# A change to a kernel

A Trainium2 kernel in raw Bass. Each change is traced through the code before it is run; then its result is given, and at the end why.

## The inputs

From the reference program:

~~~python
D_MODEL = 2048
BATCH = 1
SEQ = 256
DEPTH = 1
DEC_BATCH = 8
DEC_SEQ = 4
PAST_LEN = 2048
PAGE_SIZE = 128
N_META = 16
D_CONV = D_MODEL
CONV_W = 3
GLA_HEADS = 4
GLA_DK = D_MODEL // 2 // GLA_HEADS
GLA_DV = D_MODEL // GLA_HEADS
GLA_HK = GLA_HEADS * GLA_DK
GLA_HV = GLA_HEADS * GLA_DV
GATE_RANK = 16
GATE_NORM = 16.0
CHUNK = 64
D_FF = 4 * D_MODEL
ALPHA = (2 * DEPTH) ** 0.25
BETA = (8 * DEPTH) ** -0.25
EPS = 1e-5
SPLITS = (D_CONV, D_CONV, D_CONV, GLA_HK, GLA_HK, GLA_HV, GLA_HV, GATE_RANK, D_MODEL, D_MODEL)
D_IN_PROJ = D_CONV * 3 + GLA_HK * 2 + GLA_HV * 2 + GATE_RANK + D_MODEL * 2
kernel_name = 'gated_conv_gla_hybrid_step'
_drawn_inputs = setup_inputs
def setup_inputs(seed: int = 0) -> dict:
    key = jax.random.key(seed)
    ks = jax.random.split(key, 20)
    f32 = jnp.float32
    n = lambda k, shape, s: jax.random.normal(k, shape, f32) * s
    return {
        'x_prompt': n(ks[0], (BATCH, SEQ, D_MODEL), 1.0),
        'x_sample': n(ks[1], (DEC_BATCH, DEC_SEQ, D_MODEL), 1.0),
        'state_conv': n(ks[2], (DEPTH, DEC_BATCH, CONV_W - 1, D_CONV), 1.0),
        'state_gla': n(ks[3], (DEPTH, DEC_BATCH, GLA_HEADS, GLA_DK, GLA_DV), 1.0),
        'meta': n(ks[4], (N_META, D_MODEL), 1.0),
        'ln_in_w': 1.0 + n(ks[5], (D_MODEL,), 0.02),
        'ln_in_b': n(ks[6], (D_MODEL,), 0.02),
        'w_in': n(ks[7], (DEPTH, D_MODEL, D_IN_PROJ), D_MODEL ** -0.5),
        'conv_w': n(ks[8], (DEPTH, CONV_W, D_CONV), CONV_W ** -0.5),
        'w_a2': n(ks[9], (DEPTH, GATE_RANK, GLA_HK), GATE_RANK ** -0.5),
        'b_a2': n(ks[10], (DEPTH, GLA_HK), 0.1),
        'gn_w': 1.0 + n(ks[11], (DEPTH, GLA_DV), 0.02),
        'w_o': n(ks[12], (DEPTH, D_MODEL, D_MODEL), BETA * D_MODEL ** -0.5),
        'ln1_w': 1.0 + n(ks[13], (DEPTH, D_MODEL), 0.02),
        'ln1_b': n(ks[14], (DEPTH, D_MODEL), 0.02),
        'w1': n(ks[15], (DEPTH, D_MODEL, D_FF), D_MODEL ** -0.5),
        'w2': n(ks[16], (DEPTH, D_FF, D_MODEL), BETA * D_FF ** -0.5),
        'ln2_w': 1.0 + n(ks[17], (DEPTH, D_MODEL), 0.02),
        'ln2_b': n(ks[18], (DEPTH, D_MODEL), 0.02),
    }
def setup_inputs(seed=0):
    import zlib
    import numpy as np
    out = dict(_drawn_inputs(seed))
    spreads = {}
    factors = {'gn_w': 8.0, 'ln1_b': 2.674, 'ln2_w': 2.819, 'ln2_b': 2.841}
    for name, (base, spread) in spreads.items():
        noise = np.random.default_rng([zlib.crc32(name.encode()), seed]).standard_normal(out[name].shape)
        drawn = base * np.exp(spread * noise) if base else spread * noise
        out[name] = __import__('jax').numpy.asarray(drawn.astype(out[name].dtype))
    for name, factor in factors.items():
        out[name] = (out[name] * factor).astype(out[name].dtype)
    return out
~~~

## The kernel

This version passes the check below. Parts that the changes do not touch are left out, as marked.

~~~python
from contextlib import ExitStack
import concourse.bass as bass
from concourse import mybir
F32 = mybir.dt.float32
F32R = mybir.dt.float32r
BF16 = mybir.dt.bfloat16
ALU = mybir.AluOpType
ACT = mybir.ActivationFunctionType
AX_X = mybir.AxisListType.X
P = 128
D = 2048
KT = D // P
META, SEQ = 16, 256
NSEQ, DSEQ = 8, 4
DEC = NSEQ * DSEQ
PROMPT = META + SEQ
T = PROMPT + DEC
N = T - META
HEADS, DK, DV = 4, 256, 512
DT = DK // P
RANK = 16
FF = 4 * D
CW = 3
EPS = 1e-5
ALPHA = 2.0 ** 0.25
GW = 512
NB = GW // P
UK = 2
UNITS = KT // UK
SLOTS = 4
# ... lines 31 to 34 left out
TT = 96
NTT = N // TT
# ... lines 37 to 39 left out
WG, WA, WGA, WGB = 5 * D, 6 * D, 6 * D + RANK, 7 * D + RANK
P_INW, P_INB, P_LW, P_LB, P_BA, P_GN, P_CW = 0, 16, 32, 48, 64, 72, 76
P_ALL = P_CW + CW * KT
LEVELS = [1, 2, 4, 8, 16, 32, 64]
USES = [
    ["z0", "lev_a0", "v0", "lev_b0", "o0", "o1", "o0T", "o1T", "tail"],
    ["z1", "lev_a1", "v1", "lev_b1", "s0", "d0", "d1", "d2", "s1", "d3", "d4", "d5", "s2", "d6", "d7"],
# ... lines 47 to 53 stand in the diff
          w_a2, b_a2, gn_w, w_o, ln1_w, ln1_b, w1, w2, ln2_w, ln2_b,
          y_prompt, y_sample, conv_prompt, gla_prompt, conv_sample, gla_sample):
    w_in, w_o, w1, w2 = w_in[0], w_o[0], w1[0], w2[0]
    with ExitStack() as ctx:
        scope = [ctx]
        def sb(name, shape, dt=F32):
            return scope[-1].enter_context(nc.sbuf_tensor(name, shape, dt))
        def sem(name):
            return ctx.enter_context(nc.semaphore(name))
# ... lines 63 to 65 left out
        x_hi = sb("x_hi", [P, KT, T], F32R)
        x_lo = sb("x_lo", [P, KT, T], F32R)
        mix = sb("mix", [P, KT, N])
        ident = sb("ident", [P, P])
        ones = sb("ones", [P, P])
        params = sb("params", [P, P_ALL])
# ... lines 72 to 77 stand in the diff
        stage = sb("stage", [P, NB, N])
        consts = ExitStack()
# ... lines 80 to 82 left out
        segmask = sb("segmask", [P, NSEQ])
        carry = sb("carry", [P, T], BF16)
        a1T = sb("a1T", [RANK, T])
        stT = sb("stT", [P, KT, NSEQ * 2])
        wa2 = sb("wa2", [RANK, HEADS * DK])
        q_dec = sb("q_dec", [P, DT, NSEQ + 2, 48])
        def phase(alloc):
            with ExitStack() as inner:
                scope.append(inner)
                got = alloc()
# ... lines 93 to 102 stand in the diff
                bT=sb("bT", [P, DT, T]), qh=sb("qh", [P, DT, CHUNK]), prod=sb("prod", [P, 4, CHUNK]),
                ktok=sb("ktok", [P, 2, DT, P]), kst=sb("kst", [P, DT, 96], F32R), vst=sb("vst", [P, NB, 96], F32R),
                V=sb("V", [P, NB, T]), F=sb("F", [P, NB, N]), kt2=sb("kt2", [16, DT, P]),
                kstk=sb("kstk", [96, DT, P]), kms=sb("kms", [96, 2, DT, P], F32R), tmpA=sb("tmpA", [P, CHUNK]),
                wa2h=sb("wa2h", [RANK, DK]),
# ... lines 108 to 126 left out
        bank = [ctx.enter_context(nc.psum_tensor(f"bank{n}", [P, 512], F32)) for n in range(NB)]
        gbank = [ctx.enter_context(nc.psum_tensor(f"gbank{n}", [P, 512], F32)) for n in range(4)]
# ... lines 129 to 133 left out
        bank_full = sem("bank_full")
        bank_free = [sem(f"bank_free{n}") for n in range(NB)]
        g_full = [sem(f"g_full{n}") for n in range(4)]
        g_free = [sem(f"g_free{n}") for n in range(4)]
        x_landed = [sem(f"x_landed{i}") for i in range(3)]
        prow_landed = sem("prow_landed")
        st_landed = sem("st_landed")
# ... lines 141 to 158 stand in the diff
        ln_ready = sem("ln_ready")
        b_ready = sem("b_ready")
# ... lines 161 to 185 left out
        s0_stored = [sem(f"s0_stored{s}") for s in range(S0_SLOTS)]
        s0_updated = sem("s0_updated")
        S_final = sem("S_final")
        S_stored = sem("S_stored")
        m_ready = sem("m_ready")
        tail_stored = sem("tail_stored")
# ... lines 192 to 209 left out
        nbias_step = sem("nbias_step")
        nbias_ready = sem("nbias_ready")
# ... lines 212 to 222 stand in the diff
            return BEFORE[k] + len(USES[k]) * h + USES[k].index(use)
# ... lines 224 to 232 stand in the diff
        def w1_group(b, j):
            return FF_G + 2 * NB * b + j
# ... lines 235 to 237 left out
        def alone(engine):
            engine.sem_inc(waits_alone, 1)
# ... lines 240 to 242 left out
        def split_hi(act, g, i, with_k=None):
            s = i % SLOTS
            act.wait_ge(raw_landed[s], landed(g, i))
            if with_k is not None:
                act.wait_ge(k_landed[s], 16 * (2 * with_k + 1 + i // SLOTS))
            if i >= SLOTS:
                act.wait_ge(units_used, (UNITS - 1) * g + i - SLOTS + 1)
            elif not (isinstance(g, int) and g == 0):
                if i < SLOTS - 1:
                    act.wait_ge(units_used, (UNITS - 1) * (g - 1) + i + SLOTS + 1)
                else:
                    act.wait_ge(bank_full, banks_full(g - 1, NB - 1))
            nc.scalar.activation(w_hi[:, s, :, :], raw[:, s, :, :], ACT.Copy).then_inc(hi_ready, 1)
# ... lines 256 to 260 left out
        def dense_group(pe, g, a_hi, a_lo, cols, operand=None, between=None):
            for i in range(UNITS):
# ... lines 263 to 266 left out
                for n in range(NB):
# ... lines 268 to 271 left out
                    for kk in range(UK):
                        kt = UK * i + kk
# ... lines 274 to 291 left out
        def transpose(out, in_, rows):
            return nc.tensor.transpose(out, in_, ident[0:rows, 0:rows])
        def row_transposes(pe, first, g):
            for n in range(NB):
                pe.wait_ge(bank_free[n], bank_frees(g))
# ... lines 297 to 304 left out
        def _(sp):
            sp.dma_start(xrow[0:META, 0, :], meta).then_inc(x_landed[0], 16)
            sp.dma_start(xrow[META:P, 0, :], x_prompt[0, 0:P - META, :]).then_inc(x_landed[0], 16)
# ... lines 308 to 313 stand in the diff
                alone(sp)
                sp.dma_start(raw[:, slot, :, :], src.rearrange("(k p) c -> p k c", p=P))\
# ... lines 316 to 319 left out
            with sp.Fori(0, HEADS) as h:
                for j, first in enumerate([CC, None, WV, CX, CB, WGA, WG, WGB]):
# ... lines 322 to 324 left out
                    for i in range(UNITS):
                        s, rows = i % SLOTS, slice(i * UK * P, (i + 1) * UK * P)
                        sp.wait_ge(lo_ready, UNITS * (HG * h + j) + i + 1)
# ... lines 328 to 338 left out
            for m, (t, c) in enumerate(PIECES):
                if (t, c) == POOL_PIECE:
                    sp.wait_ge(pool_piece_ready, 1)
                else:
                    sp.wait_ge(yb_ready, m + 1)
                a, e = t * TT, (t + 1) * TT
                n_prompt = min(e, SEQ) - a
                sp.dma_start(y_prompt[0, a:a + n_prompt, c], yrow[0:n_prompt, t, c]).then_inc(out_stored, 16)
# ... lines 347 to 349 left out
            sp.wait_ge(out_stored, 16 * 2 * (NTT + 1))
            for s in range(S0_SLOTS):
                sp.wait_ge(s0_stored[s], 1 + 16 * HEADS * len(range(s, NSEQ, S0_SLOTS)))
            sp.wait_ge(S_stored, 1 + 16 * HEADS)
            sp.wait_ge(tail_stored, 1 + 32 * HEADS)
        @block.tensor
        def _(pe):
            pe.wait_ge(ident_ready, 1)
            pe.wait_ge(prow_landed, 16 * 7)
            transpose(gbank[0][:, 0:P_ALL], prow[0:P_ALL, :], P_ALL).then_inc(g_full[0], 1)
            pe.wait_ge(st_landed, 16)
# ... lines 361 to 383 stand in the diff
                    out = gbank[k][0:w, m * w:(m + 1) * w]
# ... lines 385 to 389 left out
            def state_update(h, use, keys, vals):
                for d in range(DT):
                    pe.wait_ge(g_free[1 + d], g_available(h, 1 + d, use))
                    nc.tensor.matmul(gbank[1 + d][:, :], keys[:, d, :], vals, start=True, stop=True)\
                        .then_inc(g_full[1 + d], 1)
            def seq_read(h, i, first=False):
                s = i % S0_SLOTS
                pe.wait_ge(s0_landed[s], 16 * (len(range(s, NSEQ, S0_SLOTS)) * h + i // S0_SLOTS + 1))
# ... lines 398 to 400 left out
            def seq_write(h, i):
                pe.wait_ge(kms_ready, NSEQ * h + i + 1)
# ... lines 403 to 500 left out
            with pe.Fori(1, NB) as j:
                dense_group(pe, WO_G + j, f_hi, f_lo, MIX, mix_part,
                            between=lambda: row_transposes(pe, lambda t: G_END[t] + j - 1, WO_G + j - 1))
            row_transposes(pe, lambda t: G_END[t] + NB - 1, WO_G + NB - 1)
            for m, k in enumerate([3, 0]):
                pe.wait_ge(diag_ready, m + 1)
                pe.wait_ge(g_free[k], G_END[3] + 1 if k == 3 else G_END[0] + NB)
                for t in range(NTT):
                    last = nc.tensor.matmul(gbank[k][:, t * TT:(t + 1) * TT], ones[0:TT, :], diag[0:TT, m, t, :],
                                            start=True, stop=True)
                last.then_inc(g_full[k], 1)
            def up(b):
                with pe.Fori(0, NB) as j:
                    dense_group(pe, w1_group(b, j), x_hi, x_lo, OUT, lambda i: (x1_ready[i % 2], i // 2 + 1))
# ... lines 515 to 523 left out
            with pe.Fori(1, NB) as j:
                dense_group(pe, w2_group(LAST_B, j), f_hi, f_lo, MIX, down_part(LAST_B),
                            between=lambda: row_transposes(pe, lambda t: G_END[t] + used[t] + j - 1,
                                                           w2_group(LAST_B, j - 1)))
            row_transposes(pe, lambda t: G_END[t] + used[t] + NB - 1, END_G)
        @block.scalar
# ... lines 530 to 559 stand in the diff
                    nc.scalar.activation(dst(n), bank[n][:, 0:dst(n).shape[-1]], func,
                                         scale=(scale if n < DT else 1.0)).then_inc(bank_free[n], 1)
            def normalise(h, c, k, use, rows):
                act.wait_ge(g_full[k], g_filled(h, k, use))
                nc.scalar.activation(junk[0:rows, :], gbank[k][0:rows, :], ACT.Square,
                                     accum_out=ss[0:rows, c:c + 1]).then_inc(ss_ready, 1)
                act.wait_ge(rs_ready, 3 * h + c + 1)
                act.wait_ge(g_full[2], g_filled(h, 2, f"s{c}"))
                nc.scalar.activation(vtok[0:rows, c, :], gbank[k][0:rows, :], ACT.Copy,
                                     scale=rs[0:rows, c:c + 1]).then_inc(g_free[k], 1)
            def rows_back(h, k, use, w, skip, at):
                act.wait_ge(g_full[k], g_filled(h, k, use))
# ... lines 572 to 575 left out
            def exp_level(h, lv):
                act.wait_ge(dist_ready, 7 * h + lv + 1)
                nc.scalar.activation(lev[:, lv, :, :], lev[:, lv, :, :], ACT.Exp, scale=1.0 / 16).then_inc(exp_ready, 1)
            def store_state(h, i):
                s = i % S0_SLOTS
                act.wait_ge(g_free[2], g_emptied(h, 2, f"d{i}"))
                act.dma_start(gla_sample[0, i, bass.ds(h, 1), :, :].rearrange("o (d p) v -> p (o d) v", p=P),
                              S0[:, s, :, :]).then_inc(s0_stored[s], 16)
            with act.Fori(0, HEADS) as h:
                for j in range(HG):
                    g = HG * h + j
                    for i in range(SLOTS, UNITS):
# ... lines 588 to 590 left out
                        if j == 3 and i < 7:
                            lv = i - SLOTS
                            act.wait_ge(dist_ready, 7 * h + 4 + lv + 1)
                            nc.scalar.activation(lev[:, lv, :, 0:2 * CHUNK], lev[:, lv, :, 0:2 * CHUNK], ACT.Exp,
                                                 scale=1.0 / 16).then_inc(exp_ready, 1)
# ... lines 596 to 630 left out
                    if j == 0:
                        for d in range(DT):
                            act.wait_ge(g_full[d], g_filled(h, d, f"z{d}"))
                            nc.scalar.activation(lev[:, 2, d, :], gbank[d][:, 0:T], ACT.Identity,
                                                 bias=params[:, bass.ds(P_BA + DT * h + d, 1)]).then_inc(g_free[d], 1)
# ... lines 636 to 688 left out
            for i in range(UNITS):
                act.wait_ge(norm_ready, i + 1)
                for f in range(UK * i, UK * (i + 1)):
                    last = nc.scalar.activation(mix[:, f, :], mix[:, f, :], ACT.Identity,
                                                bias=params[:, P_LB + f:P_LB + f + 1],
                                                scale=params[:, P_LW + f:P_LW + f + 1])
# ... lines 695 to 731 left out
            for i in range(SLOTS, UNITS):
                split_hi(act, END_G, i)
# ... lines 734 to 737 left out
            nc.scalar.activation(yrow[0:TT, t, c], yrow[0:TT, t, c], ACT.Identity,
                                 bias=nbias[0:TT, t:t + 1], scale=rstd[0:TT, t:t + 1]).then_inc(yn_ready, 1)
# ... lines 740 to 745 stand in the diff
                nc.vector.memset(carry[:, c:c + 1], 0.0)
            nc.vector.memset(carry[:, PROMPT:T:DSEQ], 0.0)
            nc.vector.memset(q_dec[:, :, :, :], 0.0).then_inc(const_ready, 1)
            for i, rows in enumerate([P, P, T - 2 * P]):
                dve.wait_ge(x_landed[i], 16 if i == 1 else 32)
# ... lines 751 to 781 stand in the diff
                out, b = halves(lev[:, lv % 4, :, :], 0, hi, L), halves(bT, 0, hi, L)
                nb = hi // (2 * L)
                ref = b[:, :, :, L - 1:L].to_broadcast([P, DT, nb, 2 * L])
                nc.vector.tensor_tensor(out, b, ref, ALU.subtract).then_inc(dve_step, 1)
            def negative(lv, hi):
                x = lev[:, lv, :, 0:hi]
                return nc.vector.scalar_tensor_tensor(out=x, in0=x, scalar=-1.0, in1=x, op0=ALU.mult, op1=ALU.min)
            def levels_evac(h, k, use, w, n, msk, first):
                if not first or k > 0:
                    dve.wait_ge(sc1_ready, 5 * h + k + (0 if first else 3))
                dve.wait_ge(g_full[k], g_filled(h, k, use))
# ... lines 793 to 797 left out
                dve.wait_ge(g_free[k], g_emptied(h, k, use))
# ... lines 799 to 804 left out
            def seq_state(h, i):
                s = i % S0_SLOTS
                for d in range(DT):
                    dve.wait_ge(g_full[1 + d], g_filled(h, 1 + d, f"d{i}"))
                    nc.vector.scalar_tensor_tensor(out=S0[:, s, d, :], in0=S0[:, s, d, :],
                                                   scalar=ebl[:, d, 3 + i:4 + i], in1=gbank[1 + d][:, :],
                                                   op0=ALU.mult, op1=ALU.add).then_inc(g_free[1 + d], 1)
            def prompt_state(h, c):
                for d in range(DT):
                    dve.wait_ge(g_full[1 + d], g_filled(h, 1 + d, f"s{c}"))
                    if c == 0:
                        if d == 0:
                            dve.wait_ge(S_stored, 16 * h + 1)
                        nc.vector.tensor_copy(S[:, d, :], gbank[1 + d][:, :]).then_inc(g_free[1 + d], 1)
                    else:
# ... lines 820 to 826 stand in the diff
                def link(ins):
                    ins.then_inc(dve_step, 1)
                    step[0] += 1
                    dve.wait_ge(dve_step, STEP0 + HS * h + step[0])
                for j in range(HG):
                    g = HG * h + j
                    for i in range(SLOTS, UNITS):
                        split_lo(dve, g, i)
                        if j == 1:
# ... lines 836 to 838 left out
                            dve.wait_ge(dve_step, STEP0 + HS * h + step[0])
                            negative(lv, T).then_inc(dist_ready, 1)
                        if j == 3 and i < 7:
# ... lines 842 to 846 left out
                            dve.wait_ge(dve_step, STEP0 + HS * h + step[0])
                            negative(lv - 4, 2 * CHUNK).then_inc(dist_ready, 1)
                        if j == 4 and i == SLOTS:
                            dve.wait_ge(bank_free[NB - 1], bank_frees(g - 1))
# ... lines 851 to 879 left out
                        if j == 6 and i == SLOTS:
                            dve.wait_ge(bank_free[NB - 1], bank_frees(g - 1))
# ... lines 882 to 884 left out
                    for i in range(SLOTS):
                        split_lo(dve, g + 1, i)
                        if j == 1 and i == 0:
# ... lines 888 to 896 left out
                            nc.vector.tensor_tensor(kh[:, :, PROMPT:T].rearrange("p d (c t) -> p d c t", t=DSEQ),
                                                    v[:, :, :, DSEQ - 1:DSEQ].to_broadcast([P, DT, NSEQ, DSEQ]), v,
                                                    ALU.subtract).then_inc(kd_ready, 1)
                    if j == 0:
                        dve.wait_ge(act_step, 3 * h + 3)
                        link(nc.vector.scalar_tensor_tensor(out=lev[:, 2, :, :], in0=lev[:, 2, :, :], scalar=0.0,
                                                            in1=lev[:, 3, :, :], op0=ALU.min, op1=ALU.subtract))
                        for d in range(DT):
                            last = nc.vector.tensor_tensor_scan(bT[:, d, :], carry[:, :], lev[:, 2, d, :],
                                                                0.0, ALU.mult, ALU.add)
# ... lines 907 to 912 stand in the diff
                    if j == 4:
# ... lines 914 to 917 left out
                        link(nc.vector.tensor_tensor(tmpA[0:48, 0:48], gbank[2][0:48, 0:48], mask2[0:48, 4, :], ALU.mult))
                        nc.vector.tensor_tensor(att[0:48, 2, 0:48], att[0:48, 2, 0:48], tmpA[0:48, 0:48], ALU.add)\
# ... lines 920 to 926 left out
                    if j == 7:
                        dve.wait_ge(silu_ready, h + 1)
                        dve.wait_ge(bank_free[NB - 1], bank_frees(g))
# ... lines 930 to 993 left out
            def chain(ins):
                ins.then_inc(dve_step, 1)
                n_link[0] += 1
                dve.wait_ge(dve_step, AFTER + n_link[0])
            def aggregate(n_th, free_count):
                for t in range(NTT):
                    dve.wait_ge(g_free[t], free_count(t))
                    last = nc.vector.bn_aggr(mv[0:TT, t, :], stats[0:TT, t, :, :].rearrange("p q s -> p (q s)"))
                chain(last)
                nc.vector.tensor_scalar(var[0:TT, :], mv[0:TT, :, 1], EPS, None, ALU.add).then_inc(row_stats, 1)
            aggregate(1, lambda t: G_END[t] + NB)
            for t in range(NTT):
# ... lines 1006 to 1012 stand in the diff
            dve.wait_ge(g_full[3], G_END[3] + 1)
            dve.wait_ge(g_full[0], G_END[0] + NB + 1)
            def normalise(i):
                dve.wait_ge(stage_copied, max(UK * i // NB + 1, NB - 1))
                x = mix[:, UK * i:UK * (i + 1), :]
                chain(nc.vector.tensor_tensor(x, x, gbank[3][:, None, 0:N].to_broadcast([P, UK, N]), ALU.subtract))
# ... lines 1019 to 1027 left out
            dve.sem_inc(g_free[0], 1)
            dve.sem_inc(sq2_ready, 1)
            def up(b):
                with dve.Fori(0, NB) as j:
                    g = w1_group(b, j)
                    group_splits(g)
                    dve.wait_ge(bank_free[NB - 1], bank_frees(g))
# ... lines 1035 to 1052 left out
            def last_sum(j):
                for n in range(NB):
                    dve.wait_ge(bank_full, banks_full(w2_group(LAST_B, j), n))
                    nc.vector.tensor_tensor(stage[:, n, :], mix[:, bass.ds(NB * j + n, 1), :], bank[n][:, 0:N],
                                            ALU.add).then_inc(bank_free[n], 1)
# ... lines 1058 to 1078 left out
            row_stats_of(NB - 1, lambda t: full2[t] + NB, NTT * (NB - 1))
            aggregate(2, lambda t: full2[t] + NB)
            dve.wait_ge(lnrow_landed, 32)
            for m, (t, c) in enumerate(DVE_PIECES):
                x = yrow[0:TT, t, c]
# ... lines 1084 to 1099 stand in the diff
                pstep[0] += 1
                pool.wait_ge(pool_seq, pstep[0])
            seq(nc.gpsimd.memset(ident[:, :], 0.0))
# ... lines 1103 to 1109 stand in the diff
            rights = []
            for m, L in enumerate(LEVELS):
# ... lines 1112 to 1114 left out
            seq(last)
            for m, L in enumerate(LEVELS):
                last = nc.gpsimd.affine_select(out=rights[m], in_=rights[m], compare_op=ALU.is_ge, fill=0.0, base=0,
                                               pattern=[[-2 * L, P // (2 * L)], [0, L]], channel_multiplier=1)
            seq(last)
            for m, L in enumerate(LEVELS):
                last = nc.gpsimd.affine_select(out=rights[m], in_=rights[m], compare_op=ALU.is_ge, fill=0.0, base=L - 1,
                                               pattern=[[2 * L, P // (2 * L)], [0, L]], channel_multiplier=-1)
# ... lines 1123 to 1142 stand in the diff
                pool.wait_ge(s0_stored[s], 16 * (per * h + i // S0_SLOTS) + 1)
                pool.dma_start(S0[:, s, :, :], state_gla[0, i, bass.ds(h, 1), :, :]
# ... lines 1145 to 1159 left out
            with pool.Fori(0, HEADS) as h:
# ... lines 1161 to 1166 left out
                nc.gpsimd.tensor_copy(ebl[:, :, 2:11], eb[:, :, PROMPT - 1:T:DSEQ]).then_inc(ebl_ready, 1)
                pool.wait_ge(bank_free[NB - 1], bank_frees(HG * h + 1))
                def decay(lv, hi):
                    L = LEVELS[lv]
# ... lines 1171 to 1186 left out
                for d in range(DT):
                    rows = q_dec[:, d, :, :].rearrange("p a b -> p (a b)")[:, 48 + META:48 + META + NSEQ * 52]
# ... lines 1189 to 1239 left out
            with pool.Fori(0, NB - 1) as j:
                pool.wait_ge(bank_free[NB - 1], bank_frees(WO_G + j))
# ... lines 1242 to 1244 left out
            pool.wait_ge(bank_free[NB - 1], bank_frees(WO_G + NB - 1))
            nc.gpsimd.tensor_copy(mix[:, KT - NB:KT, :], stage[:, :, :]).then_inc(stage_copied, 1)
            for s in range(S0_SLOTS):
                pool.wait_ge(s0_stored[s], 1 + 16 * HEADS * len(range(s, NSEQ, S0_SLOTS)))
            pool.wait_ge(tail_stored, 1 + 32 * HEADS)
            for row, src in ((ln_w_row, ln2_w), (ln_b_row, ln2_b)):
                pool.dma_start(row[0:TT, :], src[0:1, :].to_broadcast([TT, D])).then_inc(lnrow_landed, 16)
            for i in range(1, UNITS, 2):
                split_x1(pool, nc.gpsimd, i)
            for k in range(NB):
# ... lines 1255 to 1257 left out
                nc.gpsimd.tensor_scalar(x, x, ALPHA, None, ALU.mult).then_inc(acc_ready, 1)
            with pool.Fori(0, FB) as b:
                with pool.Fori(0, NB) as j:
# ... lines 1261 to 1263 left out
                    nc.gpsimd.tensor_copy(f_hi[:, f, :], pair[:, 1, :, :]).then_inc(fhi_ready, 1)
                    pool.wait_ge(fhi_ready, HEADS + NB * b + j + 1)
# ... lines 1266 to 1272 stand in the diff
            t, c = POOL_PIECE
            y = yrow[0:TT, t, c]
            pool.wait_ge(lnrow_landed, 32)
            pool.wait_ge(yn_ready, 1)
            nc.gpsimd.tensor_tensor(y, y, ln_w_row[0:TT, c], ALU.mult).then_inc(pool_w, 1)
            pool.wait_ge(pool_w, 1)
            nc.gpsimd.tensor_tensor(y, y, ln_b_row[0:TT, c], ALU.add).then_inc(pool_piece_ready, 1)
# ... lines 1280 to 1298 left out
~~~

## The check

Each version is built for the chip and then run in the instruction-level simulator with its race detector on. The run must end, and the outputs must be finite and agree with the reference within bounds. A version can fail by a data race, a semaphore race, a deadlock, NaN or inf, wrong values, a read of memory that it has not written, or a refusal by the build. The simulator fills memory that was never written with NaN and refuses most reads of bytes that still belong to an earlier tile.

## Change 1, to the kernel above

~~~diff
--- before.py
+++ after.py
@@ -47,7 +47,10 @@
     ["lev_a2", "v2", "lev_b2", "s0", "d0", "d1", "d2", "s1", "d3", "d4", "d5", "s2", "d6", "d7"],
     ["kT", "vst", "kst", "o2", "o2T"],
 ]
-BEFORE = [1, 1, 1, 0]
+BEFORE = [7, 6, 5, 1]
+X_BANKS = 3
+X_FIRST = [1, 1, 0]
+HF_SLOTS = 4
 S0_SLOTS = 3
 PIECE_SEQS = {5: [0, 1, 2], 6: [3, 4, 5], 7: [6, 7]}
 def build(nc, x_prompt, x_sample, state_conv, state_gla, meta, ln_in_w, ln_in_b, w_in, conv_w,
@@ -72,6 +75,7 @@
         stats = sb("stats", [P, NTT, KT // NB, 6])
         mv = sb("mv", [P, NTT, 2])
         var = sb("var", [P, NTT])
+        neg_mean = sb("neg_mean", [P, NTT])
         rstd = sb("rstd", [P, NTT])
         nbias = sb("nbias", [P, NTT])
         minus_half = sb("minus_half", [P, NTT])
@@ -93,10 +97,10 @@
                 scope.pop()
             return got
         def start_buffers():
-            return (sb("xrow", [P, 3, D]), sb("wa1", [P, KT, P]), sb("wa1_hi", [P, KT, P], F32R),
-                    sb("wa1_lo", [P, KT, P], F32R), sb("hf", [P, 2, T]), sb("prow", [P, P]), sb("strow", [16, D]),
-                    sb("stats_in", [P, 3, 4, 6]), sb("seg0", [P, NSEQ]))
-        xrow, wa1, wa1_hi, wa1_lo, hf, prow, strow, stats_in, seg0 = phase(start_buffers)
+            return (sb("xrow", [P, 3, D]), sb("wa1", [P, KT, P]), sb("wa1_hi", [P, KT, RANK], F32R),
+                    sb("wa1_lo", [P, KT, RANK], F32R), sb("hf", [P, HF_SLOTS, T]), sb("prow", [P, P]), sb("strow", [16, D]),
+                    sb("stats_in", [P, 3, 4, 6]))
+        xrow, wa1, wa1_hi, wa1_lo, hf, prow, strow, stats_in = phase(start_buffers)
         def head_buffers():
             return dict(
                 lev=sb("lev", [P, 4, DT, T]), eb=sb("eb", [P, DT, T]), kh=sb("kh", [P, DT, T]),
@@ -141,18 +145,18 @@
         wa_landed = sem("wa_landed")
         wa1_landed = sem("wa1_landed")
         row_stats = sem("row_stats")
-        row_sqrt = sem("row_sqrt")
+        row_pow = sem("row_pow")
         row_scale = sem("row_scale")
         row_done = sem("row_done")
+        last_rows_done = sem("last_rows_done")
         const_ready = sem("const_ready")
         ident_ready = sem("ident_ready")
-        hf_ready = sem("hf_ready")
         x_hi_ready = sem("x_hi_ready")
-        x_lo_ready = sem("x_lo_ready")
+        x_lo_ready = [sem("x_lo_ready_even"), sem("x_lo_ready_odd")]
         wa1_split = sem("wa1_split")
         pool_seq = sem("pool_seq")
         pool_head = sem("pool_head")
-        pool_step = sem("pool_step")
+        masks_ready = sem("masks_ready")
         dve_step = sem("dve_step")
         act_step = sem("act_step")
         z_ready = sem("z_ready")
@@ -212,11 +216,10 @@
         pool_w = sem("pool_w")
         pool_piece_ready = sem("pool_piece_ready")
         waits_alone = sem("waits_alone")
-        X_BANKS = KT
         def banks_full(g, n):
-            return X_BANKS + NB * g + n + 1
+            return NB * g + n + 1
         def bank_frees(g):
-            return X_BANKS // NB + g + 1
+            return g + 2
         def landed(g, i):
             return 16 * (2 * g + 1 + i // SLOTS)
         def g_index(h, k, use):
@@ -224,9 +227,9 @@
         def g_filled(h, k, use):
             return g_index(h, k, use) + 1
         def g_emptied(h, k, use):
-            return g_index(h, k, use) + 1 + (k == 3)
+            return g_index(h, k, use) + 1
         def g_available(h, k, use):
-            return g_index(h, k, use) + (k == 3)
+            return g_index(h, k, use)
         G_END = [BEFORE[k] + len(USES[k]) * HEADS for k in range(4)]
         WO_G, FF_G = HG * HEADS, HG * HEADS + NB
         LAST_B = FB - 1
@@ -308,6 +311,10 @@
             sp.dma_start(xrow[:, 1, :], x_prompt[0, P - META:2 * P - META, :]).then_inc(x_landed[1], 16)
             sp.dma_start(xrow[0:META, 2, :], x_prompt[0, 2 * P - META:SEQ, :]).then_inc(x_landed[2], 16)
             sp.dma_start(xrow[META:META + DEC, 2, :], x_sample.rearrange("a b d -> (a b) d")).then_inc(x_landed[2], 16)
+            for src, at, rows in [(ln_in_w, P_INW, 16), (ln_in_b, P_INB, 16), (ln1_w[0], P_LW, 16), (ln1_b[0], P_LB, 16),
+                                  (b_a2[0], P_BA, 8), (gn_w[0], P_GN, 4)]:
+                sp.dma_start(prow[at:at + rows, :], src.rearrange("(r c) -> r c", c=P)).then_inc(prow_landed, 16)
+            sp.dma_start(prow[P_CW:P_ALL, :], conv_w[0].rearrange("w (r c) -> (w r) c", c=P)).then_inc(prow_landed, 16)
             sp.dma_start(wa1[:, :, :], w_in[:, WA:WA + P].rearrange("(k p) c -> p k c", p=P)).then_inc(wa1_landed, 16)
             def load_unit(u, slot, src):
                 sp.wait_ge(lo_ready, u + 1)
@@ -361,23 +368,26 @@
             for k in range(KT):
                 last = transpose(gbank[1][:, 16 * k:16 * k + 16], strow[:, k * P:(k + 1) * P], 16)
             last.then_inc(g_full[1], 1)
-            for k in range(KT):
-                n = k % NB
-                if k >= NB:
-                    pe.wait_ge(bank_free[n], k // NB)
-                for i, rows in enumerate([P, P, T - 2 * P]):
-                    if k == 0:
-                        pe.wait_ge(row_done, i + 1)
-                    last = transpose(bank[n][:, i * P:i * P + rows], xrow[0:rows, i, k * P:(k + 1) * P], rows)
-                last.then_inc(bank_full, 1)
-            pe.wait_ge(wa1_split, 2)
-            for k in range(KT):
-                pe.wait_ge(x_lo_ready, k + 1)
-                out = gbank[2][:, 0:T]
-                nc.tensor.matmul(out, wa1_hi[:, k, :], x_hi[:, k, :], start=(k == 0), stop=False)
-                nc.tensor.matmul(out, wa1_hi[:, k, :], x_lo[:, k, :], start=False, stop=False)
-                last = nc.tensor.matmul(out, wa1_lo[:, k, :], x_hi[:, k, :], start=False, stop=(k == KT - 1))
-            last.then_inc(g_full[2], 1)
+            for k in range(KT + HF_SLOTS):
+                if k < KT:
+                    n = k % X_BANKS
+                    if X_FIRST[n] + k // X_BANKS > 0:
+                        pe.wait_ge(g_free[n], X_FIRST[n] + k // X_BANKS)
+                    for i, rows in enumerate([P, P, T - 2 * P]):
+                        if k == 0:
+                            pe.wait_ge(*((row_done, i + 1) if i < 2 else (last_rows_done, 1)))
+                        last = transpose(gbank[n][:, i * P:i * P + rows], xrow[0:rows, i, k * P:(k + 1) * P], rows)
+                    last.then_inc(g_full[n], 1)
+                if k >= HF_SLOTS:
+                    kt = k - HF_SLOTS
+                    if kt == 0:
+                        pe.wait_ge(wa1_split, 2)
+                    pe.wait_ge(x_lo_ready[kt % 2], kt // 2 + 1)
+                    out = gbank[3][0:RANK, 0:T]
+                    nc.tensor.matmul(out, wa1_hi[:, kt, :], x_hi[:, kt, :], start=(kt == 0), stop=False)
+                    nc.tensor.matmul(out, wa1_hi[:, kt, :], x_lo[:, kt, :], start=False, stop=False)
+                    last = nc.tensor.matmul(out, wa1_lo[:, kt, :], x_hi[:, kt, :], start=False, stop=(kt == KT - 1))
+            last.then_inc(g_full[3], 1)
             def level(h, k, c, c0, w, entries, use):
                 pe.wait_ge(g_free[k], g_available(h, k, use))
                 for m, buf in enumerate(entries):
@@ -530,30 +540,31 @@
         def _(act):
             act.dma_start(wa2[:, :], w_a2[0]).then_inc(wa_landed, 16)
             act.dma_start(strow[:, :], state_conv[0].rearrange("a b d -> (a b) d")).then_inc(st_landed, 16)
-            for i in range(SLOTS):
-                split_hi(act, 0, i)
-            act.wait_ge(wa1_landed, 16)
-            nc.scalar.activation(wa1_hi[:, :, :], wa1[:, :, :], ACT.Copy).then_inc(wa1_split, 1)
-            for i, rows in enumerate([P, P, T - 2 * P]):
-                act.wait_ge(row_stats, i + 1)
-                nc.scalar.activation(rstd[0:rows, i:i + 1], rstd[0:rows, i:i + 1], ACT.Sqrt).then_inc(row_sqrt, 1)
+            def normalise_rows(i):
                 act.wait_ge(row_scale, i + 1)
-                nc.scalar.activation(xrow[0:rows, i, :], xrow[0:rows, i, :], ACT.Identity,
-                                     bias=nbias[0:rows, i:i + 1], scale=rstd[0:rows, i:i + 1]).then_inc(row_done, 1)
+                nc.scalar.activation(xrow[:, i, :], xrow[:, i, :], ACT.Identity, bias=nbias[:, i:i + 1],
+                                     scale=rstd[:, i:i + 1]).then_inc(row_done, 1)
+            normalise_rows(0)
             act.wait_ge(g_full[0], 1)
             nc.scalar.activation(params[:, :], gbank[0][:, 0:P_ALL], ACT.Copy).then_inc(g_free[0], 1)
+            normalise_rows(1)
             act.wait_ge(g_full[1], 1)
             nc.scalar.activation(stT[:, :, :], gbank[1][:, 0:16 * KT], ACT.Copy).then_inc(g_free[1], 1)
+            act.wait_ge(wa1_landed, 16)
+            nc.scalar.activation(wa1_hi[:, :, :], wa1[:, :, 0:RANK], ACT.Copy).then_inc(wa1_split, 1)
             act.wait_ge(g_free[0], 1)
             for k in range(KT):
-                act.wait_ge(bank_full, k + 1)
-                if k >= 2:
-                    act.wait_ge(x_lo_ready, k - 1)
-                nc.scalar.activation(hf[:, k % 2, :], bank[k % NB][:, 0:T], ACT.Identity,
+                n = k % X_BANKS
+                act.wait_ge(g_full[n], X_FIRST[n] + k // X_BANKS + 1)
+                if k >= HF_SLOTS:
+                    act.wait_ge(x_lo_ready[k % 2], (k - HF_SLOTS) // 2 + 1)
+                nc.scalar.activation(hf[:, k % HF_SLOTS, :], gbank[n][:, 0:T], ACT.Identity,
                                      bias=params[:, P_INB + k:P_INB + k + 1],
-                                     scale=params[:, P_INW + k:P_INW + k + 1]).then_inc(bank_free[k % NB], 1)
-            act.wait_ge(g_full[2], 1)
-            nc.scalar.activation(a1T[:, :], gbank[2][0:RANK, 0:T], ACT.Copy).then_inc(g_free[2], 1)
+                                     scale=params[:, P_INW + k:P_INW + k + 1]).then_inc(g_free[n], 1)
+                if k % NB == NB - 1:
+                    split_hi(act, 0, k // NB)
+            act.wait_ge(g_full[3], 1)
+            nc.scalar.activation(a1T[:, :], gbank[3][0:RANK, 0:T], ACT.Copy).then_inc(g_free[3], 1)
             def evacuate(g, dst, func, scale=1.0):
                 for n in range(NB):
                     act.wait_ge(bank_full, banks_full(g, n))
@@ -740,6 +751,8 @@
         @block.vector
         def _(dve):
             dve.sem_inc(lo_ready, SLOTS)
+            for n in range(NB):
+                dve.sem_inc(bank_free[n], 1)
             nc.vector.memset(carry[:, :], 1.0).then_inc(dve_step, 1)
             dve.wait_ge(dve_step, 1)
             for c in (0, CHUNK, 2 * CHUNK):
@@ -751,31 +764,32 @@
                 for q in range(4):
                     last = nc.vector.bn_stats(stats_in[0:rows, i, q, :], xrow[0:rows, i, q * 512:(q + 1) * 512])
                 last.then_inc(dve_step, 1)
-                dve.wait_ge(dve_step, 3 * i + 2)
+                dve.wait_ge(dve_step, 2 * i + 2)
                 nc.vector.bn_aggr(mv[0:rows, i, :], stats_in[0:rows, i, :, :].rearrange("p q s -> p (q s)"))\
                     .then_inc(dve_step, 1)
-                dve.wait_ge(dve_step, 3 * i + 3)
-                nc.vector.tensor_scalar(rstd[0:rows, i:i + 1], mv[0:rows, i, 1:2], EPS, None, ALU.add)\
+                dve.wait_ge(dve_step, 2 * i + 3)
+                nc.vector.tensor_scalar(var[0:rows, i:i + 1], mv[0:rows, i, 1:2], EPS, None, ALU.add)
+                nc.vector.tensor_scalar(neg_mean[0:rows, i:i + 1], mv[0:rows, i, 0:1], -1.0, None, ALU.mult)\
                     .then_inc(row_stats, 1)
-                dve.wait_ge(row_sqrt, i + 1)
-                nc.vector.reciprocal(rstd[0:rows, i:i + 1], rstd[0:rows, i:i + 1]).then_inc(dve_step, 1)
-                dve.wait_ge(dve_step, 3 * i + 4)
-                nc.vector.scalar_tensor_tensor(out=nbias[0:rows, i:i + 1], in0=mv[0:rows, i, 0:1], scalar=-1.0,
-                                               in1=rstd[0:rows, i:i + 1], op0=ALU.mult, op1=ALU.mult)\
-                    .then_inc(row_scale, 1)
+            dve.wait_ge(row_pow, 3)
+            x, i = xrow[0:T - 2 * P, 2, :], 2
+            nc.vector.tensor_scalar(x, x, mv[0:T - 2 * P, i, 0:1], rstd[0:T - 2 * P, i:i + 1], ALU.subtract, ALU.mult)\
+                .then_inc(last_rows_done, 1)
+            for k in range(KT):
+                n = k % X_BANKS
+                dve.wait_ge(g_free[n], X_FIRST[n] + k // X_BANKS + 1)
+                nc.vector.tensor_copy(x_hi[:, k, :], hf[:, k % HF_SLOTS, :]).then_inc(x_hi_ready, 1)
+                if k % 2 == 0:
+                    dve.wait_ge(x_hi_ready, k + 1)
+                    nc.vector.tensor_tensor(x_lo[:, k, :], hf[:, k % HF_SLOTS, :], x_hi[:, k, :].bitcast(F32),
+                                            ALU.subtract).then_inc(x_lo_ready[0], 1)
+                if k == 0:
+                    dve.wait_ge(wa1_split, 1)
+                    nc.vector.tensor_tensor(wa1_lo[:, :, :], wa1[:, :, 0:RANK], wa1_hi[:, :, :].bitcast(F32),
+                                            ALU.subtract).then_inc(wa1_split, 1)
             for i in range(SLOTS):
                 split_lo(dve, 0, i)
-            dve.wait_ge(wa1_split, 1)
-            nc.vector.tensor_tensor(wa1_lo[:, :, :], wa1[:, :, :], wa1_hi[:, :, :].bitcast(F32), ALU.subtract)\
-                .then_inc(wa1_split, 1)
-            dve.wait_ge(pool_step, 1)
-            for q in range(3):
-                nc.vector.tensor_copy(segmask[32 * q:32 * q + 32, :], seg0[0:32, :])
-            for k in range(KT):
-                dve.wait_ge(bank_free[k % NB], k // NB + 1)
-                nc.vector.tensor_copy(x_hi[:, k, :], hf[:, k % 2, :]).then_inc(x_hi_ready, 1)
-            dve.wait_ge(g_free[2], 1)
-            dve.sem_inc(g_free[3], 1)
+            dve.wait_ge(g_free[3], 1)
             def halves(ap, lo, hi, L):
                 return ap[:, :, lo:hi].rearrange("p d (b l) -> p d b l", l=2 * L)
             def distance(h, lv, L, hi):
@@ -820,7 +834,7 @@
                         nc.vector.scalar_tensor_tensor(out=S[:, d, :], in0=S[:, d, :], scalar=ebl[:, d, c:c + 1],
                                                        in1=gbank[1 + d][:, :], op0=ALU.mult, op1=ALU.add)\
                             .then_inc(g_free[1 + d], 1)
-            STEP0 = 10
+            STEP0 = 7
             HS = 7 + 2 * NB + 4
             with dve.Fori(0, HEADS) as h:
                 step = [0]
@@ -907,6 +921,7 @@
                         last.then_inc(b_ready, 1)
                         dve.wait_ge(b_ready, h + 1)
                     if j == 2:
+                        dve.wait_ge(masks_ready, 1)
                         for c in range(2):
                             levels_evac(h, c, f"lev_a{c}", CHUNK, 4, mask[:, 0:4, :], True)
                         levels_evac(h, 2, "lev_a2", 48, 4, mask2[0:48, 0:4, :], True)
@@ -1006,7 +1021,7 @@
                 last = nc.vector.tensor_scalar(diag[0:TT, 0, t, :], ident[0:TT, 0:TT], mv[0:TT, t, 0:1], None, ALU.mult)
             last.then_inc(diag_ready, 1)
             split_lo(dve, FF_G, SLOTS - 1)
-            dve.wait_ge(row_scale, 4)
+            dve.wait_ge(row_scale, 3)
             for t in range(NTT):
                 last = nc.vector.tensor_scalar(diag[0:TT, 1, t, :], ident[0:TT, 0:TT], rstd[0:TT, t:t + 1], None, ALU.mult)
             last.then_inc(diag_ready, 1)
@@ -1084,16 +1099,12 @@
                 nc.vector.scalar_tensor_tensor(out=x, in0=x, scalar=mv[0:TT, t, 0:1], in1=ln_w_row[0:TT, c],
                                                op0=ALU.subtract, op1=ALU.mult).then_inc(yw_ready, 1)
                 if m == 0:
-                    dve.wait_ge(row_scale, 5)
+                    dve.wait_ge(row_scale, 4)
                 dve.wait_ge(yw_ready, m + 1)
                 nc.vector.scalar_tensor_tensor(out=x, in0=x, scalar=rstd[0:TT, t:t + 1], in1=ln_b_row[0:TT, c],
                                                op0=ALU.mult, op1=ALU.add).then_inc(yb_ready, 1)
         @block.gpsimd
         def _(pool):
-            for src, at, rows in [(ln_in_w, P_INW, 16), (ln_in_b, P_INB, 16), (ln1_w[0], P_LW, 16), (ln1_b[0], P_LB, 16),
-                                  (b_a2[0], P_BA, 8), (gn_w[0], P_GN, 4)]:
-                pool.dma_start(prow[at:at + rows, :], src.rearrange("(r c) -> r c", c=P)).then_inc(prow_landed, 16)
-            pool.dma_start(prow[P_CW:P_ALL, :], conv_w[0].rearrange("w (r c) -> (w r) c", c=P)).then_inc(prow_landed, 16)
             pstep = [0]
             def seq(ins):
                 ins.then_inc(pool_seq, 1)
@@ -1103,7 +1114,21 @@
             nc.gpsimd.affine_select(out=ident[:, :], in_=ident[:, :], compare_op=ALU.not_equal, fill=1.0, base=0,
                                     pattern=[[-1, P]], channel_multiplier=1).then_inc(ident_ready, 1)
             nc.gpsimd.memset(ones[:, :], 1.0)
-            nc.gpsimd.memset(minus_half[:, :], -0.5)
+            seq(nc.gpsimd.memset(minus_half[:, :], -0.5))
+            for i, rows in enumerate([P, P, T - 2 * P]):
+                pool.wait_ge(row_stats, i + 1)
+                nc.gpsimd.tensor_tensor(rstd[0:rows, i:i + 1], var[0:rows, i:i + 1], minus_half[0:rows, 0:1], ALU.pow)\
+                    .then_inc(row_pow, 1)
+                if i < 2:
+                    pool.wait_ge(row_pow, i + 1)
+                    nc.gpsimd.tensor_tensor(nbias[0:rows, i:i + 1], neg_mean[0:rows, i:i + 1], rstd[0:rows, i:i + 1],
+                                            ALU.mult).then_inc(row_scale, 1)
+            for started in (*s0_stored, S_stored, tail_stored):
+                pool.sem_inc(started, 1)
+            for k in range(1, KT, 2):
+                pool.wait_ge(x_hi_ready, k + 1)
+                nc.gpsimd.tensor_tensor(x_lo[:, k, :], hf[:, k % HF_SLOTS, :], x_hi[:, k, :].bitcast(F32), ALU.subtract)\
+                    .then_inc(x_lo_ready[1], 1)
             seq(nc.gpsimd.memset(mask[:, :, :], 0.0))
             nc.gpsimd.affine_select(out=mask[:, 0, :], in_=mask[:, 0, :], compare_op=ALU.not_equal, fill=1.0, base=0,
                                     pattern=[[-1, P]], channel_multiplier=1)
@@ -1123,20 +1148,19 @@
             seq(last)
             seq(nc.gpsimd.tensor_copy(mask2[0:48, :, :], mask[0:48, 0:5, 0:48]))
             nc.gpsimd.memset(mask2[0:48, 3:5, META:48], 0.0)
-            seq(nc.gpsimd.memset(seg0[0:32, :], 1.0))
-            seq(nc.gpsimd.affine_select(out=seg0[0:32, :], in_=seg0[0:32, :], compare_op=ALU.is_ge, fill=0.0, base=0,
-                                        pattern=[[-DSEQ, NSEQ]], channel_multiplier=1))
-            nc.gpsimd.affine_select(out=seg0[0:32, :], in_=seg0[0:32, :], compare_op=ALU.is_ge, fill=0.0, base=DSEQ - 1,
-                                    pattern=[[DSEQ, NSEQ]], channel_multiplier=-1).then_inc(pool_step, 1)
-            for started in (*s0_stored, S_stored, tail_stored):
-                pool.sem_inc(started, 1)
-            for k in range(KT):
-                pool.wait_ge(x_hi_ready, k + 1)
-                nc.gpsimd.tensor_tensor(x_lo[:, k, :], hf[:, k % 2, :], x_hi[:, k, :].bitcast(F32), ALU.subtract)\
-                    .then_inc(x_lo_ready, 1)
+            groups = [segmask[32 * q:32 * q + 32, :] for q in range(3)]
+            seq(nc.gpsimd.memset(segmask[:, :], 1.0))
+            for rows in groups:
+                last = nc.gpsimd.affine_select(out=rows, in_=rows, compare_op=ALU.is_ge, fill=0.0, base=0,
+                                               pattern=[[-DSEQ, NSEQ]], channel_multiplier=1)
+            seq(last)
+            for rows in groups:
+                last = nc.gpsimd.affine_select(out=rows, in_=rows, compare_op=ALU.is_ge, fill=0.0, base=DSEQ - 1,
+                                               pattern=[[DSEQ, NSEQ]], channel_multiplier=-1)
+            last.then_inc(masks_ready, 1)
             pool.wait_ge(wa_landed, 16)
             pool.wait_ge(const_ready, 1)
-            pool.wait_ge(g_free[2], 1)
+            pool.wait_ge(g_free[3], 1)
             def load_state(h, i):
                 s = i % S0_SLOTS
                 per = len(range(s, NSEQ, S0_SLOTS))
@@ -1266,7 +1290,7 @@
                     nc.gpsimd.tensor_tensor(f_lo[:, f, :], pair[:, 1, :, :], f_hi[:, f, :].bitcast(F32), ALU.subtract)\
                         .then_inc(f_ready, 1)
             inverse_deviation(5)
-            pool.wait_ge(row_scale, 5)
+            pool.wait_ge(row_scale, 4)
             nc.gpsimd.tensor_tensor(nbias[0:TT, :], mv[0:TT, :, 0], rstd[0:TT, :], ALU.mult).then_inc(nbias_step, 1)
             pool.wait_ge(nbias_step, 1)
             nc.gpsimd.tensor_scalar(nbias[0:TT, :], nbias[0:TT, :], -1.0, None, ALU.mult).then_inc(nbias_ready, 1)
~~~

### Trace

1. Inventory, in the diff's order.
 - Constants: `BEFORE` goes from [1, 1, 1, 0] to [7, 6, 5, 1], `X_BANKS` from KT to 3; `X_FIRST` and `HF_SLOTS` are new.
 - Buffers: `neg_mean` is new, `wa1_hi`/`wa1_lo` shrink to 16 columns, `hf` has 4 slots, `seg0` goes.
 - Semaphores: `row_pow`, `last_rows_done`, two `x_lo_ready` and `masks_ready` replace `row_sqrt`, `hf_ready`, one `x_lo_ready` and `pool_step`.
 - Counts: `banks_full` and `bank_frees` lose the x phase; `g_emptied` and `g_available` lose `(k == 3)`.
 - SP: issues the seven `prow` DMAs.
 - PE: the x transposes use gbank 0 to 2; the a1 product goes to gbank 3, four trips behind.
 - ACT: normalises rows 0 and 1, fills `hf`, interleaves `split_hi`.
 - DVE: bank credits, statistics, third row block, even `x_lo`, `wa1_lo`, `STEP0 = 7`, a mask wait, `row_scale` waits 3 and 4.
 - Pool: pow, `nbias`, odd `x_lo`, `segmask`, final `row_scale` wait 4.

2. Space. `hf` grows by 2*304*4 = 2432 bytes per partition, while the two `wa1` halves shrink by 2*16*112*4 = 14336 bytes. The start phase gets smaller, so space closes.

3. Row statistics. `dve_step` is 1 after the `carry` memset, and each block adds two: waits 2 and 3, then 4 and 5, then 6 and 7. `STEP0 = 7` agrees. `var` is written without its own increment; the next DVE instruction, `neg_mean`, carries `row_stats`. Are both covered? ScalarE and VectorE queues are strict FIFO on the Trainium skill's PSUM page, and the producing instruction carries the increment; the instruction before it in that FIFO is `var`. Neither depends on the other. Pool waits `row_stats, i + 1`, writes `rstd`, waits `row_pow, i + 1`, and writes `nbias` for i < 2. ACT's `row_scale` waits 1 and 2 therefore cover both operands. The third block waits `row_pow, 3` and uses `mv` and `rstd` as fp32 scalars of one dtype. `minus_half` is written under `seq(...)` before its first read. This closes.

4. Later row counts. `row_stats` still reaches 3, then 4 and 5 through `aggregate`. `row_scale` now has two early increments instead of three, so the former waits 4 and 5 become 3 and 4. The three changed waits are consistent. The body of `inverse_deviation` is left out; its printed argument 5 fits a `row_stats` count.

5. x transposes. Bank 0 takes k = 0, 3, 6, 9, 12, 15 after the parameter fill: 7 fills. Bank 1 takes 1, 4, 7, 10, 13 after the state fill: 6. Bank 2 takes 2, 5, 8, 11, 14: 5. Bank 3 takes the a1 product: 1. `BEFORE` matches. At k = 0 PE waits g_free[0] >= 1; at k = 3, g_free[0] >= 2; at k = 15, g_free[0] >= 6. ACT at k = 15 waits g_full[0] >= 7. No bank is refilled early.

6. `hf` ring. At k = 4 ACT waits the even semaphore for 1, at k = 5 the odd one for 1, at k = 15 the odd one for (11 // 2) + 1 = 6, which is trip k = 11. Each increment follows the `x_hi` copy of that slot, so both reads of the slot are over. Could PE's lag make a cycle? PE's matmul for kt = 0 comes after the transpose of k = 4, while `x_lo` 0 needs only the transpose of k = 0. `wa1_split` reaches 2 from ACT and then from DVE at k = 0, before ACT needs anything from gbank 3. At k = 19 the last matmul waits odd >= 8 and raises g_full[3] to 1. No cycle appears. The a1 accumulation stays in bank 3 while transposes touch banks 0 to 2, so no `first_mm` clears its bits.

7. Dense banks. DVE gives each `bank_free` one credit. ACT frees group 0 to 2, and `bank_frees(0)` is 2. `banks_full(0, 0)` is 1, the first increment of `bank_full` now that the transposes have left those banks. Formerly the pair was four x frees plus g + 1. The offset moved consistently; the wait lines inside `dense_group` are left out.

8. Interleaved splits. At k = 3, 7, 11, 15 ACT calls `split_hi(act, 0, 0..3)`, which for g = 0 and i < 4 waits only for `raw_landed`. SP loads these units on DVE's four `lo_ready` credits. DVE's `split_lo` calls follow its k loop. Nothing loops back.

9. Masks and `segmask`. The three `affine_select` slices start at partitions 0, 32 and 64, with `seq(last)` between the passes. DVE waits `masks_ready, 1` before `levels_evac`. Pool's odd `x_lo` loop precedes the masks and does not need them. Readers of `segmask` are left out.

10. gbank 3 through the heads. Formerly `BEFORE[3]` was 0, and `dve.sem_inc(g_free[3], 1)` put one credit into `g_free[3]` that no fill matched; hence `(k == 3)` in the helpers. That credit is deleted. ACT's evacuation to `a1T` now gives the first free, matched by the first fill. The five uses "kT", "vst", "kst", "o2", "o2T" run in four heads: 20 fills and 20 frees. `g_available(0, 3, "kT")` = 1 is met by the `a1T` free, and `g_filled(0, 3, "kT")` = 2 is the second fill. `g_emptied(3, 3, "o2T")` = 1 + 15 + 4 + 1 = 21. Inside the heads the helpers close.

11. Do the uses after the heads agree as well? `G_END[3]` was 0 + 20 = 20 and is now 1 + 20 = 21. The unchanged PE line is `pe.wait_ge(g_free[k], G_END[3] + 1 if k == 3 else G_END[0] + NB)`. Formerly it asked for 21, and the semaphore held 1 credit + 20 frees = 21. Now it asks for 22, and the semaphore holds 1 `a1T` free + 20 head frees = 21.

12. Can anything else supply the missing free? `row_transposes` after `w_o` is given thresholds per t, with t in the three row tiles, so gbank 0 to 2. DVE's `dve.wait_ge(g_full[3], G_END[3] + 1)` expects the next fill after the heads, formerly the 21st and now the 22nd, to be the very matmul group behind this PE wait. So no other fill of gbank 3 lies between. That DVE wait is right with the new `G_END`; only the `g_free` wait has kept the offset of the deleted credit. Parts of the head bodies are left out, but the helper counts fix one free per use.

13. Consequence. PE stops at m = 0, k = 3, before the mean broadcast. `g_full[3]` stays at 21, so DVE stops at `dve.wait_ge(g_full[3], 22)` and `normalise` never runs. ACT then waits at `norm_ready`, and the output DMAs on SP never get their semaphores. No later instruction frees gbank 3 without passing PE.

14. Ranking. The start phase, dense counts and head counts close on the printed lines. The stale `+ 1` is met on every schedule after the last `w_o` group. The forecast is a deadlock with PE waiting for `g_free[3]` at 22 against a final 21.

Verdict before the run: it deadlocks (chance of passing: 4 in 100).

### Result

The version deadlocked.

~~~text
DeadlockException: Deadlock detected!
simulate(): machine quiescent with 33 timeline(s) still parked — deadlock:
  core 0 I-3815: parked on SemWait { wait: SyncWait { sync_type: semaphore, id: 123, ant_name: Some("g_free3"), wait_mode: sem_ge_imm, wait_value: Some(22), wait_reg: None }, receive_overhead_ns: 29 }
  core 0 I-6040: parked on SemWait { wait: SyncWait { sync_type: semaphore, id: 190, ant_name: Some("norm_ready"), wait_mode: sem_ge_imm, wait_value: Some(1), wait_reg: None }, receive_overhead_ns: 8 }
[cut]
~~~

## Trying a fix

Steps 10 to 12 found this fault: PE instruction I-3815 is parked on g_free3 for 22, `G_END[3] + 1` with `G_END[3]` at 21, while only 21 frees come. ACT's park on norm_ready for 1 follows, as step 13 says. The repair must drop that `+ 1`.

~~~diff
--- before.py
+++ after.py
@@ -515,5 +515,5 @@
             for m, k in enumerate([3, 0]):
                 pe.wait_ge(diag_ready, m + 1)
-                pe.wait_ge(g_free[k], G_END[3] + 1 if k == 3 else G_END[0] + NB)
+                pe.wait_ge(g_free[k], G_END[3] if k == 3 else G_END[0] + NB)
                 for t in range(NTT):
                     last = nc.tensor.matmul(gbank[k][:, t * TT:(t + 1) * TT], ones[0:TT, :], diag[0:TT, m, t, :],
~~~

The wait becomes 21, which the `a1T` free and the 20 head frees supply, and it still covers the last read of gbank 3 before the refill. The refill raises `g_full[3]` to 22, which DVE's unchanged wait expects. The risk is a second stale count behind this point, such as a later use of gbank 3 or a `row_scale` wait in left-out lines, or a race that the deadlock hid. The printed later waits agree, so passing is likely. Chance of passing: 85 in 100.

The patched version passed the check.

The run confirms that 21 frees of gbank 3 suffice and that nothing behind this wait deadlocks, races or gives wrong values in the simulator; the patched version was not run on a chip. The patch cures the fault and gives up no part of the change: PE still waits for the last head free before the refill. The forecast's worry about a second stale count in left-out lines did not come true.

## Why change 1 failed

A wait for at least a count never passes if the increments that can come without that wait having passed stay below the count. The old `+ 1` stood for the unmatched credit of `dve.sem_inc(g_free[3], 1)`, which kept the frees of gbank 3 one ahead of its fills and so made the former wait satisfiable. With the `a1T` evacuation as a real free, `BEFORE[3]` already counts it inside `G_END[3]`.

By the code's own counts a chip would hang as well; the debugging page of the Trainium skill lists an unsatisfiable semaphore wait as a usual cause of a hang (not run).

The trace in hindsight. The forecast of the trace was right, by the true cause. Step 11 decided it with its count of what the semaphore holds against what PE asks for, and step 13 foresaw the stop at `norm_ready`. Step 12 rested partly on left-out head bodies; the message settles that no extra free arrives. Step 2 concluded too soon that space closes: it left out `neg_mean`, which is allocated outside the start phase, holds 3*4 = 12 bytes per partition and counts in every phase. The build of the patched version shows that they fit. The run got as far as this wait, so the start phase did not hang, and the patched version, which differs in this one line, settles in the simulator what steps 7 and 9 had to leave to left-out lines.

To carry over. When a change removes an unmatched semaphore credit and puts a real fill and free in its place, recompute every wait on that semaphore, including those written with a bare `+ 1` outside the helper functions that carried the offset.
